# A change to a kernel

A Trainium2 kernel in raw Bass. Each change is traced through the code before it is run; then its result is given, and at the end why.

## The inputs

From the reference program:

~~~python
D_MODEL = 1024
BATCH = 1
SEQ = 512
DEPTH = 2
CTX_LEN = 256
GRID_W = 64
N_EVEN = (DEPTH + 1) // 2
N_ODD = DEPTH // 2
N_MOD = 9
D_FF = 2816
NORM_EPS = 1e-6
NEG_INF = -1e30
ROPE_BASE = 10000.0
NA_HEADS = 8
NA_HD = 64
NA_WIN_H = 8
NA_WIN_W = 16
NA_QB_W = 16
NA_KB_W = NA_QB_W + NA_WIN_W
NA_PROJ = 3 * NA_HEADS * NA_HD
DN_HEADS = 4
DN_DK = 128
DN_DV = 128
DN_CONV = 5
DN_CHUNK = 64
DN_QKV = DN_HEADS * (2 * DN_DK + DN_DV)
DN_PROJ = DN_QKV + DN_HEADS * DN_DV + 4 * DN_HEADS
EVEN_PROJ = NA_PROJ + DN_PROJ
EVEN_MIX_W = NA_HEADS * NA_HD + DN_HEADS * DN_DV
SWA_HEADS = 16
SWA_KV_HEADS = 4
SWA_HD = 64
SWA_WINDOW = 128
SWA_BLOCK = 128
ODD_PROJ = (SWA_HEADS + 2 * SWA_KV_HEADS) * SWA_HD
ODD_MIX_W = SWA_HEADS * SWA_HD
kernel_name = "hybrid_na_deltanet_swa_prefix_dit"
_drawn_inputs = setup_inputs
def setup_inputs(seed: int = 0) -> dict:
    key = jax.random.key(seed)
    ks = jax.random.split(key, 20)
    f32 = jnp.float32
    def nrm(k, shape, fan_in, gain=1.0):
        return jax.random.normal(k, shape, f32) * (gain * fan_in ** -0.5)
    dt = jnp.exp(jax.random.uniform(ks[14], (N_EVEN, 2, DN_HEADS), f32, math.log(1e-3), math.log(1e-1)))
    return {
        "x": jax.random.normal(ks[0], (BATCH, SEQ, D_MODEL), f32),
        "c": jax.random.normal(ks[1], (BATCH, D_MODEL), f32),
        "ctx": jax.random.normal(ks[2], (BATCH, CTX_LEN, D_MODEL), f32),
        "c_ctx": jax.random.normal(ks[3], (D_MODEL,), f32),
        "ada_w": nrm(ks[4], (DEPTH, D_MODEL, N_MOD * D_MODEL), D_MODEL, 0.5),
        "ada_b": 0.02 * jax.random.normal(ks[5], (DEPTH, N_MOD * D_MODEL), f32),
        "norm_g": 1.0 + 0.02 * jax.random.normal(ks[6], (DEPTH, 3, D_MODEL), f32),
        "ffn_w_up": nrm(ks[7], (DEPTH, 2, D_MODEL, 2 * D_FF), D_MODEL),
        "ffn_w_down": nrm(ks[8], (DEPTH, 2, D_FF, D_MODEL), D_FF),
        "even_w_in": nrm(ks[9], (N_EVEN, D_MODEL, EVEN_PROJ), D_MODEL),
        "even_w_out": nrm(ks[10], (N_EVEN, EVEN_MIX_W, D_MODEL), EVEN_MIX_W),
        "na_rpb": 0.1 * jax.random.normal(ks[11], (N_EVEN, NA_HEADS, 2 * NA_WIN_H - 1, 2 * NA_WIN_W - 1), f32),
        "dn_conv_w": nrm(ks[12], (N_EVEN, DN_CONV, DN_QKV), DN_CONV),
        "dn_a_log": jnp.log(jax.random.uniform(ks[13], (N_EVEN, 2, DN_HEADS), f32, 1.0, 16.0)),
        "dn_dt_bias": dt + jnp.log(-jnp.expm1(-dt)),
        "dn_norm_w": 1.0 + 0.02 * jax.random.normal(ks[15], (N_EVEN, DN_DV), f32),
        "odd_w_in": nrm(ks[16], (N_ODD, D_MODEL, ODD_PROJ), D_MODEL),
        "odd_w_out": nrm(ks[17], (N_ODD, ODD_MIX_W, D_MODEL), ODD_MIX_W),
        "swa_sink": jax.random.normal(ks[18], (N_ODD, SWA_HEADS), f32),
        "final_norm_g": 1.0 + 0.02 * jax.random.normal(ks[19], (D_MODEL,), f32),
    }
def setup_inputs(seed=0):
    import zlib
    import numpy as np
    out = dict(_drawn_inputs(seed))
    spreads = {}
    factors = {'norm_g': 7.243,
     'na_rpb': 23.609,
     'dn_norm_w': 8.0,
     'swa_sink': 8.0,
     'final_norm_g': 8.127}
    for name, (base, spread) in spreads.items():
        noise = np.random.default_rng([zlib.crc32(name.encode()), seed]).standard_normal(out[name].shape)
        drawn = base * np.exp(spread * noise) if base else spread * noise
        out[name] = __import__('jax').numpy.asarray(drawn.astype(out[name].dtype))
    for name, factor in factors.items():
        out[name] = (out[name] * factor).astype(out[name].dtype)
    return out
~~~

## The kernel

This version passes the check below. Parts that the changes do not touch are left out, as marked.

~~~python
import numpy as np
import concourse.bass as bass
from concourse import mybir
from contextlib import ExitStack
D = 1024
T_LAT, T_CTX = 512, 256
T = T_LAT + T_CTX
P = 128
KD = D // P
DEPTH = 2
N_MOD = 9
D_FF = 2816
# ... lines 13 to 23 left out
ADA_BUFS = 3
ADA_FIRST = KD
# ... lines 26 to 31 stand in the diff
LATE_NORMS = (0, 1, 2, 3, 4, 5)
TU = T + 2
# ... lines 34 to 40 left out
    for part, n in enumerate(PARTS):
# ... lines 42 to 88 left out
def group_of(u):
    return u // 4 if u < 24 else 6 + (u - 24) // 2
def first_unit(u):
    return 0 if u < 24 else 24
def last_unit(u):
    return 23 if u < 24 else 55
def first_of_group(u):
    return u % (4 if u < 24 else 2) == 0
def last_of_group(u):
    return u % (4 if u < 24 else 2) == (3 if u < 24 else 1)
# ... lines 99 to 105 left out
    both = lambda kind, *r: [(kind, r[0], d, *r[1:]) for d in range(2)]
# ... lines 107 to 141 left out
RESIDUAL = ("down", "out")
# ... lines 143 to 150 left out
def build(nc, a, out, items):
# ... lines 152 to 154 left out
    slot_of = {x: n for n, (x, _, _) in enumerate(slots)}
    slot_at = np.concatenate([[0], np.cumsum([P * k * w for _, k, w in slots])]).tolist()
    number = {x: i for i, x in enumerate(items)}
    plan = ada_plan(items)
# ... lines 159 to 165 stand in the diff
    conv_no = {x: i for i, x in enumerate([x for x in items if x[0] == "proj" and x[2] in ("dq", "dk", "dv")])}
    stage_no = {x: i for i, x in enumerate([x for x in items if x[0] == "proj" and x[2] in ("z", "nq", "nk", "nv")])}
    odd_no = {x: i for i, x in enumerate([x for x in items if x[0] == "proj" and x[1] == 1])}
    pt_act_no = {x: i + 1 for i, x in enumerate([x for x in items if x[0] == "PT" and not 16 <= x[1] < 24])}
    proj_order = [x for x in items if x[0] == "proj" and x[1] == 0]
    res_no = {x: i for i, x in enumerate([x for x in items if x[0] in RESIDUAL])}
    squares = {}
    residuals = []
# ... lines 174 to 179 left out
    norm_items = [x for x in items if x[0] == "norm"]
# ... lines 181 to 189 left out
    with ExitStack() as ctx:
        def sb(name, shape, dt=f32):
            return ctx.enter_context(nc.sbuf_tensor(name, shape, dt))
        def sem(name):
            return ctx.enter_context(nc.semaphore(name))
# ... lines 195 to 198 left out
        ada_w = [sb(f"ada_w{i}", [P, D]) for i in range(ADA_BUFS)]
        cb = sb("cb", [P, 2, D])
        ada_b = sb("ada_b", [P, DEPTH, N_MOD, KD])
        norm_g = sb("norm_g", [P, DEPTH * 3 + 1, KD])
        mod = sb("mod", [P, DEPTH, N_MOD, KD, 2])
        mean_w = sb("mean_w", [P, P])
        ones_w = sb("ones_w", [P, P])
        ident = sb("ident", [P, P])
# ... lines 207 to 212 left out
        c_cols, scale_one = sb("c_cols", [P, KD, 2]), sb("scale_one", [P, KD])
        stats = sb("stats", [P, 2 * T])
        sumsq, std = stats[:, 0:T], stats[:, T:2 * T]
        rstd = sb("rstd", [P, TU])
# ... lines 217 to 220 left out
        def region(name):
            guard = ExitStack()
            return guard, lambda n, shape, dt=f32: guard.enter_context(nc.sbuf_tensor(n, shape, dt))
        guard_u, ub = region("u")
        uh = ub("uh", [P, KD, TU], f32r)
        ul = ub("ul", [P, KD, TU], f32r)
        guard, tb = region("start")
        scale_w = [tb(f"scale_w{i}", [P, D]) for i in range(KD)]
        ada_start = [tb(f"ada_start{i}", [P, D]) for i in range(ADA_FIRST)]
        guard.close()
        guard, fb = region("ffn")
        ah = fb("ah", [P, KD, TU], f32r)
        al = fb("al", [P, KD, TU], f32r)
        ada_product = fb("ada_product", [P, D])
        guard_g, gb = region("gates")
        sg = [gb(f"sg{i}", [P, TU]) for i in range(2)]
        af = [gb(f"af{i}", [P, TU]) for i in range(2)]
# ... lines 238 to 284 left out
        y_out = [raw[k // 2][:, T_LAT * (k % 2):T_LAT * (k % 2) + T_LAT] for k in range(KD)]
# ... lines 286 to 303 left out
        psum = ctx.enter_context(nc.psum_tensor("psum", [P, 4096], f32))
        ident_loaded, const_loaded = sem("ident_loaded"), sem("const_loaded")
        c_cols_loaded, c_rows_loaded, c_rows_ready, terms_loaded = (sem(n) for n in
            "c_cols_loaded c_rows_loaded c_rows_ready terms_loaded".split())
# ... lines 308 to 314 stand in the diff
        ada_summed = sem("ada_summed")
        ada_biased = sem("ada_biased")
        hi_split, lo_split = sem("hi_split"), sem("lo_split")
        product_done = sem("product_done")
        eps_set = sem("eps_set")
        mod_ready = sem("mod_ready")
        squared, sq_summed, std_ready, rstd_ready = sem("squared"), sem("sq_summed"), sem("std_ready"), sem("rstd_ready")
        silu_done, glu_done, a_hi, a_lo = sem("silu_done"), sem("glu_done"), sem("a_hi"), sem("a_lo")
        h_updated = sem("h_updated")
        late_hi, late_lo, shift_hi, shift_lo = sem("late_hi"), sem("late_lo"), sem("shift_hi"), sem("shift_lo")
        ones_set, scaled, conv_biased, ab_biased = sem("ones_set"), sem("scaled"), sem("conv_biased"), sem("ab_biased")
        (conv_centre, conv_tap, convolved, staged, l2_squared, l2_std, l2_inv, l2_done, ab_read, gate_chain, gates_ready,
         cum_read, cum_scaled) = (sem(n) for n in
            "conv_centre conv_tap convolved staged l2_squared l2_std l2_inv l2_done ab_read gate_chain gates_ready cum_read cum_scaled".split())
        (dif_done, decay_ready, em_ready, eq_ready, lmat_done, a_ready, at_ready, qk_ready, x1_ready, y1_ready, n_ready, y_ready,
         x_ready, vb_ready, kd_ready, r_ready, qs_ready, vn_ready, s_ready, o_part, o_ready) = (sem("dn_" + n) for n in
            "dif_done decay_ready em_ready eq_ready lmat_done a_ready at_ready qk_ready x1_ready y1_ready n_ready y_ready x_ready vb_ready kd_ready r_ready qs_ready vn_ready s_ready o_part o_ready".split())
        (o_summed, o_std, o_inv, o_normed, dny_read, dny_hi, dny_lo) = (sem("dn_" + n) for n in
            "o_summed o_std o_inv o_normed y_read y_hi y_lo".split())
        z_loaded = [sem(f"z_loaded{j}") for j in range(len(zt))]
        rows_ready, rows_stored, rows_loaded = sem("rows_ready"), sem("rows_stored"), [sem(f"rows_loaded{d}") for d in range(2)]
        rotate_loaded = sem("rotate_loaded")
        masks_loaded, table_made, bias_made, nv_loaded, nqk_loaded, m8_loaded, rope_loaded = (sem(n) for n in
            "masks_loaded table_made bias_made nv_loaded nqk_loaded m8_loaded rope_loaded".split())
        bias_loaded = [sem(f"bias_loaded{i}") for i in range(3)]
        rpb_loaded, rpb_scaled, rpb_stored, bias_masked, bias_zeroed = (sem(n) for n in
            "rpb_loaded rpb_scaled rpb_stored bias_masked bias_zeroed".split())
        raw_bias_loaded = [sem(f"raw_bias_loaded{i}") for i in range(2)]
        bias_stored = [sem(f"bias_stored{i}") for i in range(2)]
        sink_scaled, sink_set, wmask_loaded = sem("sink_scaled"), sem("sink_set"), sem("wmask_loaded")
        (max_done, neg_max, exp_done, p0_normed, p1_normed, pt_first, pt_act, pt_dve, inv_done, y_hi, y_lo, v_read, odd_read, rope_mul,
         rope_done) = (sem("at_" + n) for n in
# ... lines 347 to 353 stand in the diff
            return 2 * x[1] + x[2]
        def decay_tile(st, d):
# ... lines 356 to 360 left out
        def released(x):
            kind = x[0]
            n = no[kind][x] + 1
            if x in scaled_no:
                return [(scaled, scaled_no[x] + 1)]
            if kind == "start":
                return [(start_gain, KD)]
            if kind in RESIDUAL:
                return [(h_updated, res_no[x] + 1)]
            if kind == "dnV" and x[1] == LAST:
                return [(vb_ready, n)]
            if kind == "dnK":
                return [(r_ready, group(x) - 1), (qs_ready, group(x) - 1)]
            if kind == "S":
                return [(max_done, 2 * x[1] + 2)]
            if kind == "O":
                return [(y_lo, group_of(x[1]) + 1)]
            if kind == "PT":
                return [(pt_dve, n)] + ([(pt_act, pt_act_no[x])] if x in pt_act_no else [])
            if kind == "cum":
                return [(cum_read, 2)]
            if kind == "rows":
                return [(rows_ready, 1)]
            if kind == "dnT":
                return [(at_ready, 2 * n), (qk_ready, n)]
            return [({"norm": std_ready, "l2": l2_std,
                      "cum": cum_read, "dnA": lmat_done, "dnN": n_ready, "dnY": y_ready, "dnX": x_ready, "dnV": kd_ready,
# ... lines 388 to 393 stand in the diff
        for x in items:
            kind = x[0]
            if kind in ("dnA", "dnT"):
                place[x] = (4 + 2 * x[2], 2)
# ... lines 398 to 407 left out
            elif kind == "PT":
                place[x] = (2 if x[1] % 2 else 4, 1 if 16 <= x[1] < 24 else 2)
            elif kind == "O":
                place[x] = (7 if x[1] >= 24 else 6 + group_of(x[1]) % 2, 1)
# ... lines 412 to 418 stand in the diff
                place[x] = {("cum",): (0, 1), ("proj", 0, "nv", 3): (2, 2)}.get(x, (2 * (turn % 4), 2))
                turn += x != ("norm", 0)
        tenants, before = {}, {}
        for x in items:
            banks = range(place[x][0], sum(place[x]))
            if x[0] in ("S", "PT") and wide(x[1]):
                p = x[1] % 2
                banks = PT_BANKS[p] if x[0] == "PT" else SCORE_BANKS[p, 0] + SCORE_BANKS[p, 1]
# ... lines 427 to 436 stand in the diff
        def banks_of(x):
# ... lines 438 to 443 stand in the diff
            if x[0] == "norm":
                return [LAT] if x[1] >= 5 else [LAT, CTX]
# ... lines 446 to 514 left out
        def score_parts(u, a_):
            at = first_score(u, a_)
            for col, n, k in attention(u, a_)[1]:
                cut = min(n, -(at + col) % 512 or n)
                yield at + col, k[:, 0:cut]
                if cut < n:
                    yield at + col + cut, k[:, cut:n]
# ... lines 522 to 537 left out
        def group_bank(x):
            u = x[1]
            return banks_of(x) if u < 24 else banks_of(x)[:, 256 * (u % 4 // 2):256 * (u % 4 // 2) + 256]
        def y_target(t, u):
            b = group_of(u)
            if b < 4:
                return t[:, 0:4, 0:T_LAT].rearrange("p k (r c) -> p k r c", c=GRID_W)[:, :, :, 16 * b:16 * b + 16]
            if b < 6:
                return t[:, 0:4, T_LAT + P * (b - 4):T_LAT + P * (b - 4) + P]
            n, k = divmod(u - 24, KD)
            return t[:, k - 1:k + 1, P * n:P * n + P]
        def y_source(bank, u):
            if u < 16:
                return bank.rearrange("p (k r c) -> p k r c", r=ROWS, c=16)
            return bank.rearrange("p (k q) -> p k q", q=P)
# ... lines 553 to 596 left out
        def _(sp):
            weights_asked = [0]
            def load_raw(last):
                for n in range(weights_asked[0], min(last + 1, len(slots))):
                    _, k, w = slots[n]
                    if n >= RAW_SLOTS:
                        sp.wait_ge(lo_split, n - RAW_SLOTS + 1)
                    src = a["w"][slot_at[n]:slot_at[n + 1]].rearrange("(p c) -> p c", p=P)
                    sp.dma_start(raw[n % RAW_SLOTS][:, 0:k * w], src).then_inc(raw_loaded[n % RAW_SLOTS], 16)
                weights_asked[0] = max(weights_asked[0], last + 1)
# ... lines 607 to 622 stand in the diff
            sp.dma_start(conv_w[:, :, :], a["conv_w"]).then_inc(const_loaded, 16)
            sp.dma_start(rpb_s[0:120, :], a["rpb"]).then_inc(rpb_loaded, 16)
# ... lines 625 to 663 left out
            for x in items:
# ... lines 665 to 739 left out
                if x == ("proj", 1, "k", 0):
                    sp.wait_ge(h_updated, res_no[x_before("proj", 1)] + 1)
                    for dst, src in ((rope_c, "rope_c"), (rope_s, "rope_s"), (rope_p, "rope_p")):
                        sp.dma_start(dst[:, :], a[src]).then_inc(rope_loaded, 16)
# ... lines 744 to 751 stand in the diff
        def _(pool):
            nc.gpsimd.memset(eps[:, :], EPS).then_inc(eps_set, 1)
            nc.gpsimd.memset(rstd[:, 0:1], 1.0).then_inc(ones_set, 1)
            nc.gpsimd.memset(rstd[:, TU - 1:TU], 1.0).then_inc(ones_set, 1)
            done = [FUSED]
            def split_up_to(n_slots):
                while done[0] < min(n_slots, len(slots)):
                    n = done[0]
                    _, k, w = slots[n]
                    pool.wait_ge(lo_split, n)
                    pool.wait_ge(hi_split, n + 1)
                    nc.gpsimd.tensor_tensor(wl[n % SPLIT_SLOTS][:, 0:k * w], raw[n % RAW_SLOTS][:, 0:k * w],
                                            wh[n % SPLIT_SLOTS][:, 0:k * w].bitcast(f32), ALU.subtract).then_inc(lo_split, 1)
                    done[0] += 1
            def norm_heads(u):
                pool.wait_ge(inv_done, u + 1)
                for a_, normed in ((0, p0_normed), (1, p1_normed)):
# ... lines 769 to 774 stand in the diff
                        .then_inc(rpb_scaled, 1)
                if x[0] == "dnA":
# ... lines 777 to 780 left out
                    nc.gpsimd.tensor_tensor(below_tile(x[1], d), decay_tile(x[1], d), over_heads(STRICT[d]), ALU.mult).then_inc(em_ready, 1)
# ... lines 782 to 784 left out
                elif x[0] == "dnT":
                    d, n, b = x[2], group(x), work(x)
                    pool.wait_ge(a_ready, n + 1)
                    nc.gpsimd.tensor_tensor(dX[b][:, :, :], dA[b][:, :, :], over_heads(LEVEL[d]), ALU.mult).then_inc(x1_ready, 1)
# ... lines 789 to 826 left out
        def _(act):
            done = [0]
            def split_up_to(n_slots):
                while done[0] < min(n_slots, len(slots)):
                    n = done[0]
                    _, k, w = slots[n]
                    act.wait_ge(raw_loaded[n % RAW_SLOTS], 16 * (n // RAW_SLOTS + 1))
                    if n >= SPLIT_SLOTS:
                        act.wait_ge(product_done, number[slots[n - SPLIT_SLOTS][0]] + 1)
                    nc.scalar.activation(wh[n % SPLIT_SLOTS][:, 0:k * w], raw[n % RAW_SLOTS][:, 0:k * w],
                                         ACT.Copy).then_inc(hi_split, 1)
                    done[0] += 1
# ... lines 839 to 844 left out
            def exponential(u, a_):
                act.wait_ge(neg_max, u + 1)
                if u >= 24:
                    act.wait_ge(sink_set, u - 23)
                p = prob(u, a_) if u < 24 else prob_o[u % PROBS][:, a_, 0:width(u) + 1]
                nc.scalar.activation(p, p, ACT.Exp, bias=snb[:, u, a_:a_ + 1], scale=float(HD) ** -0.5,
                                     accum_out=sden[:, u, a_:a_ + 1]).then_inc(exp_done, 1)
# ... lines 852 to 869 left out
            def y_high(x):
                u = x[1]
                act.wait_ge(product_done, number[x] + 1)
                dst, src = y_target(uh if u < 24 else ah, u), y_source(group_bank(x), u)
                for k in range(dst.shape[1]):
                    ins = nc.scalar.activation(dst[:, k], src[:, k], ACT.Copy)
                ins.then_inc(y_hi, 1)
# ... lines 877 to 880 left out
            def late_high(x, q):
                m, high = x[1], u_buffers(x[1])[0]
# ... lines 883 to 897 left out
            def finish_product(x):
# ... lines 899 to 901 left out
                parts = pieces(x)
# ... lines 903 to 906 left out
                elif x[0] == "up":
                    g, c = glu_no[x[1:]], x[4]
                    act.wait_ge(glu_done, g + 1)
                    high = a_of(x)[0]
# ... lines 911 to 969 left out
            def gates():
# ... lines 971 to 974 left out
                nc.scalar.activation(ea[:, :], rows[:, 0:8], ACT.Exp).then_inc(gate_chain, 1)
                act.wait_ge(gate_chain, 3)
# ... lines 977 to 994 stand in the diff
                act.wait_ge(start_shift, k + 1)
                shift_high(0, k, uh).then_inc(shift_hi, 1)
                square(0, k)
            for x in items:
                i = number[x]
                split_up_to(sum(number[y] <= i + 2 for y, _, _ in slots))
                if x[0] == "norm":
                    m = norm_no[x]
                    last = segs_of(x)[-1][1]
# ... lines 1004 to 1010 left out
                    nc.scalar.activation(std[:, 0:last], banks_of(x)[:, 0:last], ACT.Sqrt,
                                         bias=eps[:, :]).then_inc(std_ready, 1)
# ... lines 1013 to 1018 stand in the diff
                    if x == ("proj", 0, "nv", 0):
                        split_up_to(slot_of["proj", 0, "nv", 3] + 1)
                        gates()
                elif x[0] == "l2":
# ... lines 1023 to 1026 left out
                    nc.scalar.activation(l2_root, banks_of(x)[:, 0:T], ACT.Sqrt, bias=eps[:, :]).then_inc(l2_std, 1)
# ... lines 1028 to 1079 left out
                elif x[0] == "PT":
                    u = x[1]
                    if x in pt_act_no:
# ... lines 1083 to 1086 left out
                            act.wait_ge(dny_read, STEPS)
                        for c in range(4, 2 * width(u) // P, 4):
# ... lines 1089 to 1098 stand in the diff
                    act.wait_ge(convolved, 12)
                    if j >= 2:
# ... lines 1101 to 1130 left out
        def _(dve):
            def add_square(m, i):
                k = KD * m + i
                dve.wait_ge(squared, k + 1)
                if i == 0:
                    w = segs_of(norm_items[m])[-1][1]
                    nc.vector.tensor_copy(sumsq[:, 0:w], sq[0][:, 0:w]).then_inc(sq_summed, 1)
                else:
                    dve.wait_ge(sq_summed, k)
                    w = segs_of(norm_items[m])[-1][1]
                    nc.vector.tensor_tensor(sumsq[:, 0:w], sumsq[:, 0:w], sq[i % 2][:, 0:w], ALU.add).then_inc(sq_summed, 1)
            def shift_low(m, k):
                high, low = u_buffers(m)
                for v, col in ((0, TU - 1), (1, 0)):
                    ins = nc.vector.tensor_tensor(low[:, k, col:col + 1], mod[:, m // 3, 3 * (m % 3), k, v:v + 1],
                                                  high[:, k, col:col + 1].bitcast(f32), ALU.subtract)
                return ins
            def late_low(x, q):
                m, (high, low) = x[1], u_buffers(x[1])
                if m and q == 0:
                    dve.wait_ge(shift_hi, KD + late_no[m])
                    for k in range(KD):
                        ins = shift_low(m, k)
                    ins.then_inc(shift_lo, 1)
                dve.wait_ge(late_hi, KD * late_no[m] + q + 1)
                for v, (lo, hi) in enumerate((LAT, CTX)):
                    cols = u_cols(lo, hi)
                    ins = nc.vector.scalar_tensor_tensor(out=low[:, q, cols], in0=h[:, q, lo:hi],
                                                         scalar=mod[:, m // 3, 3 * (m % 3) + 1, q, v:v + 1],
                                                         in1=high[:, q, cols].bitcast(f32), op0=ALU.mult, op1=ALU.subtract)
                ins.then_inc(late_lo, 1)
# ... lines 1162 to 1181 left out
            def finish_product(x):
                scale_product(x)
                parts = pieces(x)
                if x[0] == "up":
# ... lines 1186 to 1193 left out
                    high, low = a_of(x)
# ... lines 1195 to 1202 left out
            def conv_taps(c):
# ... lines 1204 to 1206 left out
                for n, j in enumerate((0, 1, 3, 4)):
# ... lines 1208 to 1210 left out
                    for (lo, hi), t, _ in pieces(proj_order[c]):
                        first, last = lo - min(sh, 0), hi - max(sh, 0)
# ... lines 1213 to 1216 left out
            def gates():
# ... lines 1218 to 1221 left out
                nc.vector.scalar_tensor_tensor(out=decay[:, :, :], in0=decay[:, :, :], scalar=-1.0,
                                               in1=ea[:, :].unsqueeze(1).to_broadcast([P, STEPS, 8]),
                                               op0=ALU.mult, op1=ALU.mult).then_inc(gates_ready, 1)
            def start_gains(k):
                dve.wait_ge(start_product_done, k + 1)
# ... lines 1227 to 1234 stand in the diff
                if n:
                    dve.wait_ge(lo_split, n)
                nc.vector.tensor_tensor(wl[n][:, :], raw[n][:, :], wh[n][:, :].bitcast(f32), ALU.subtract).then_inc(lo_split, 1)
            def o_inverses(group, first, last):
                dve.wait_ge(o_std, group + 1)
                nc.vector.reciprocal(oss[:, first:last, :], oss[:, first:last, :]).then_inc(o_inv, 1)
                dve.wait_ge(o_inv, group + 1)
            def o_norms(first, last):
                for j in range(first, last):
                    oa = o_acc[:, DNY[j], :].rearrange("p (h e) -> p h e", e=P)
                    nc.vector.tensor_tensor(oa, oa, oss[:, j, :].unsqueeze(2).to_broadcast([P, 4, P]), ALU.mult).then_inc(o_normed, 1)
            def y_low(j):
                dve.wait_ge(dny_hi, j + 1)
                nc.vector.tensor_tensor(ul[:, 4:8, u_tile(DNY[j])], y_tile(DNY[j]), uh[:, 4:8, u_tile(DNY[j])].bitcast(f32),
                                        ALU.subtract).then_inc(dny_lo, 1)
# ... lines 1250 to 1304 left out
            def decay_difference(st, d):
                b = 2 * (st % 2) + d
                dve.wait_ge(rows_loaded[d], 16 * st)
                nc.vector.tensor_tensor(dE[b][:, :, :], dG[d][:, :, :], per_head(gc, SCAN[d][st], d), ALU.subtract).then_inc(dif_done, 1)
            def ada_chunk(c, between=None):
                layer, t, j = c
                n = ada_no[c]
                if n < ADA_FIRST:
                    dve.wait_ge(start_loaded[n], 16)
                    w, product = ada_start[n], start_product
                else:
                    dve.wait_ge(ada_loaded[n % ADA_BUFS], 16 * ((n - ADA_FIRST - (n - ADA_FIRST) % ADA_BUFS) // ADA_BUFS + 1))
                    w, product = ada_w[n % ADA_BUFS], ada_product
                for v in range(2):
                    if v and between is not None:
                        start_gains(between)
                    if on_dve(n) + v:
                        dve.wait_ge(ada_summed, on_dve(n) + v)
# ... lines 1323 to 1328 stand in the diff
                    y_low(dny_low_at[x])
                    dve.wait_ge(dny_lo, 2)
# ... lines 1331 to 1338 left out
            def ada_term(layer, t):
                m = term_no[layer, t]
                spread_out = lambda v: v.unsqueeze(2).to_broadcast([P, KD, 2])
                dst = mod[:, layer, t, :, :]
                dve.wait_ge(ada_summed, on_dve(ada_no[layer, t, KD - 1] + 1))
                nc.vector.tensor_tensor(dst, dst, spread_out(ada_b[:, layer, t, :]), ALU.add).then_inc(ada_biased, 1)
                dve.wait_ge(ada_biased, m + 1)
                if t % 3 == 1:
                    nc.vector.scalar_tensor_tensor(out=dst, in0=dst, scalar=1.0, in1=spread_out(norm_g[:, 3 * layer + t // 3, :]),
                                                   op0=ALU.add, op1=ALU.mult).then_inc(mod_ready, 1)
                else:
                    nc.vector.tensor_scalar(dst, dst, 1.0 if t in (0, 3, 5, 6) else 0.5, None, ALU.mult).then_inc(mod_ready, 1)
            dve.wait_ge(terms_loaded, 32)
# ... lines 1352 to 1366 stand in the diff
                shift_low(0, k).then_inc(shift_lo, 1)
            add_square(0, KD - 1)
            dve.wait_ge(const_loaded, CONSTS)
            for x in items:
                i = number[x]
                if x[0] == "norm":
                    m = norm_no[x]
                    dve.wait_ge(std_ready, m + 1)
                    if x == final:
                        nc.vector.reciprocal(rstd[:, 0:T_LAT // P], std[:, 0:T_LAT // P]).then_inc(rstd_ready, 1)
# ... lines 1377 to 1383 left out
                        for y in ahead[x[1]]:
                            finish_product(y)
# ... lines 1386 to 1392 stand in the diff
                    if x not in put_off:
                        finish_product(x)
# ... lines 1395 to 1399 left out
                elif x[0] == "abt":
                    dve.wait_ge(product_done, i + 1)
                    nc.vector.tensor_tensor(ab[:, :, :], banks_of(x)[:, 0:96].rearrange("p (t c) -> p t c", c=16),
                                            rows[:, 8:24].unsqueeze(1).to_broadcast([P, STEPS, 16]), ALU.add).then_inc(ab_read, 1)
# ... lines 1404 to 1482 left out
                elif x[0] == "rope":
# ... lines 1484 to 1487 left out
                    dst = sw_k[:, r, 0:T_LAT] if r < 2 else sq_q[:, r - 2, :]
# ... lines 1489 to 1493 left out
                elif x[0] == "S":
# ... lines 1495 to 1504 left out
                    if wide(u) and u % 2 == 0:
                        dve.wait_ge(product_done, number[("S", u + 1)] + 1)
# ... lines 1507 to 1512 left out
                    nc.vector.tensor_scalar(snb[:, u, :], smx[:, u, :], -float(HD) ** -0.5, None, ALU.mult).then_inc(neg_max, 1)
                    if u % 2 == 0 and u > first_unit(u) or u == first_unit(u) + 1:
                        inverse(u - 1)
                elif x[0] == "PT":
                    u = x[1]
                    if u == last_unit(u) - 1:
                        inverse(u + 1)
# ... lines 1520 to 1535 stand in the diff
                        dve.wait_ge(h_updated, res_no[x] - KD + 1)
                    for v, (lo, hi) in enumerate(segs_of(x)):
                        ins = nc.vector.scalar_tensor_tensor(out=h[:, k, lo:hi], in0=banks_of(x)[:, lo:hi],
                                                             scalar=mod[:, x[1], gate_term(x), k, v:v + 1],
                                                             in1=h[:, k, lo:hi], op0=ALU.mult, op1=ALU.add)
# ... lines 1541 to 1547 stand in the diff
                        if q == KD - 1 and norm_items[m] != final:
                            add_square(m, q)
                if x[0] in ("dnN", "dnX") and x[2] == 1:
# ... lines 1551 to 1566 left out
        def _(pe):
            def dense_step(x, k, xh, xl):
                n, pair = slot_of[x], banks_of(x)
# ... lines 1570 to 1596 left out
            for x in items:
                i = number[x]
                pair = banks_of(x)
                for y in before[x]:
                    for signal in released(y):
# ... lines 1602 to 1607 stand in the diff
                        pe.wait_ge(shift_lo, k + 1)
                        for y in fused:
# ... lines 1610 to 1620 left out
                elif x[0] == "norm":
                    if x[1] == 0:
                        pe.wait_ge(const_loaded, CONSTS)
                        pe.wait_ge(ident_loaded, 16)
# ... lines 1625 to 1635 left out
                    for lo, hi in segs_of(x):
                        ins = nc.tensor.matmul(pair[:, lo:hi], mean_w[:, :], sumsq[:, lo:hi], start=True, stop=True)
                    ins.then_inc(product_done, 1)
# ... lines 1639 to 1647 stand in the diff
                    for t in range(STEPS):
                        ins = nc.tensor.transpose(pair[:, 16 * t:16 * t + 16], t_ab[0:16, u_cols(P * t, P * t + P)], ident[0:16, 0:16])
                    ins.then_inc(product_done, 1)
                elif x in slot_of:
                    m = u_source(x)
                    ready = None
                    if x[0] in ("gate", "up", "proj") and fresh_norm[0] != m:
                        fresh_norm[0] = m
                        pe.wait_ge(shift_lo, KD + late_no[m])
# ... lines 1657 to 1660 left out
                    if x[0] == "out" and x[2] == 0:
                        pe.wait_ge(y_lo, 6 if x[1] == 0 else 22)
                        pe.wait_ge(dny_lo, STEPS)
                    src = a_of(x) if x[0] == "down" else u_of(x)
# ... lines 1665 to 1804 left out
                elif x[0] == "S":
                    u = x[1]
                    if u == 0:
# ... lines 1808 to 1814 stand in the diff
                    ins.then_inc(product_done, 1)
                elif x[0] == "PT":
# ... lines 1817 to 1839 left out
def feature_major(v):
    return v.reshape(-1, P, v.shape[-1]).transpose(1, 0, 2)
# ... lines 1842 to 1901 left out
def layouts(inputs, items):
    x = np.concatenate([inputs["x"][0], inputs["ctx"][0]], 0).T
    ada = inputs["ada_w"].reshape(DEPTH, D, N_MOD, KD, P).transpose(0, 2, 3, 4, 1)
    gs = np.concatenate([inputs["norm_g"].reshape(DEPTH * 3, D), inputs["final_norm_g"][None]], 0)
    parts = [feature_major(weight_of(y, n, inputs)).reshape(-1) for n, (y, _, _) in enumerate(weight_slots(items))]
    return {
# ... lines 1908 to 1913 stand in the diff
        "norm_gT": gs.reshape(-1, KD, P).transpose(2, 0, 1),
        "rows": np.concatenate([inputs["dn_a_log"][0].reshape(-1), inputs["dn_dt_bias"][0].reshape(-1), np.zeros(8, np.float32),
                                np.concatenate([inputs["swa_sink"][0][query_heads(t)] for t in range(KD)])])[None],
# ... lines 1917 to 1922 left out
def kernel(**inputs):
    import concourse.bacc as bacc
    from concourse.bass_utils import run_bass_kernel_spmd
    inputs = {k: np.asarray(v) for k, v in inputs.items()}
# ... lines 1927 to 1935 left out
~~~

## The check

Each version is built for the chip and then run in the instruction-level simulator with its race detector on. The run must end, and the outputs must be finite and agree with the reference within bounds. A version can fail by a data race, a semaphore race, a deadlock, NaN or inf, wrong values, a read of memory that it has not written, or a refusal by the build. The simulator fills memory that was never written with NaN and refuses most reads of bytes that still belong to an earlier tile.

## Change 1, to the kernel above

~~~diff
--- before.py
+++ after.py
@@ -26,6 +26,7 @@
 ADA_LAG = 4
 RAW_LEAD = 2
 FUSED = 3
+POOL_OUT = 2
 NEG = -1e30
 PROBS = 4
 V_TILES = 9
@@ -159,7 +160,7 @@
     ada_order = ada_chunks(0, [0]) + [c for i in sorted(plan) for c in plan[i]]
     ada_no = {c: n for n, c in enumerate(ada_order)}
     term_no = {c[:2]: n for n, c in enumerate([c for c in ada_order[ADA_FIRST:] if c[2] == KD - 1])}
-    on_dve = lambda n: 2 * n
+    on_dve = lambda n: 2 * max(n - 1, 0)
     norm_no = {x: i for i, x in enumerate([x for x in items if x[0] == "norm"])}
     glu_no = {x[1:]: i for i, x in enumerate([x for x in items if x[0] == "up"])}
     no = {kind: {x: i for i, x in enumerate([x for x in items if x[0] == kind])} for kind in {x[0] for x in items}}
@@ -308,7 +309,7 @@
         tile_loaded = [sem(f"tile_loaded{i}") for i in range(KD)]
         c_cols_ready, scale_one_set, start_gain, start_shift = (sem(n) for n in
             "c_cols_ready scale_one_set start_gain start_shift".split())
-        start_product_done = sem("start_product_done")
+        start_product_done, shift_product_done = sem("start_product_done"), sem("shift_product_done")
         raw_loaded = [sem(f"raw_loaded{i}") for i in range(RAW_SLOTS)]
         start_loaded = [sem(f"start_loaded{i}") for i in range(ADA_FIRST)]
         ada_loaded = [sem(f"ada_loaded{i}") for i in range(ADA_BUFS)]
@@ -347,7 +348,8 @@
             "max_done neg_max exp_done p0_normed p1_normed pt_first pt_act pt_dve inv_done y_hi y_lo v_read odd_read rope_mul rope_done".split())
         abs_done = sem("dn_abs_done")
         spilled_by = [sem(f"spilled_by{i}") for i in range(2)]
-        out_ready, out_stored = sem("out_ready"), sem("out_stored")
+        out_ready, out_ready_pool, out_stored = sem("out_ready"), sem("out_ready_pool"), sem("out_stored")
+        gained, spread_again, spread_copied = sem("gained"), sem("spread_again"), sem("spread_copied")
         def work(x):
             return 2 * (x[1] % 2) + x[2]
         def group(x):
@@ -388,6 +390,8 @@
                       "dnU": vn_ready, "dnO": o_ready, "dny": dny_read, "vt": v_read, "rope": rope_done, "abt": ab_read}[kind], n)]
         def wide(u):
             return u >= 24 and 0 < (u - 24) // KD < 3
+        def late_bank(u):
+            return wide(u) and wide(u - 3) and u % 2 == 0
         SCORE_BANKS = {(0, 0): (0, 1), (0, 1): (3, 4), (1, 0): (1, 2), (1, 1): (4, 5)}
         PT_BANKS = [(6, 0, 3), (2, 5, 1)]
         place, turn = {}, 0
@@ -412,7 +416,7 @@
             elif x == final:
                 place[x] = (0, 4)
             elif kind == "spread":
-                place[x] = (4, 1)
+                place[x] = (4, 2)
             elif kind in ("vt", "start"):
                 place[x] = (6 if kind == "start" else 4, 2)
             else:
@@ -427,10 +431,12 @@
             before[x] = list(dict.fromkeys(tenants[b] for b in banks if b in tenants and not (x[0] == "S" and tenants[b] == ("S", x[1] - 1))))
             if x[0] == "PT" and wide(x[1]) and x[1] % 2:
                 before[x] = [y for y in before[x] if y[0] != "S"]
+            if x[0] == "S" and late_bank(x[1]):
+                before[x].remove(("PT", x[1] - 3))
             if x[0] == "O":
                 mine = [y for y in before[x] if y[0] == "O" and (y[1] < 24) == (x[1] < 24)]
                 if mine:
-                    before[x] = [("O", 4 * group_of(x[1]) - 5)] if x[1] < 24 else [("O", 24 + 2 * (group_of(x[1]) - 6) - 3)]
+                    before[x] = [("O", 4 * group_of(x[1]) - 5)] if x[1] < 24 else [("O", x[1] - 1)]
                     before[x] = [y for y in before[x] if first_of_group(x[1]) and y in number and (y[1] < 24) == (x[1] < 24)]
                 x = next(("O", u) for u in range(x[1], 56) if last_of_group(u))
             tenants.update({b: x for b in banks})
@@ -438,6 +444,8 @@
             return psum[:, 512 * place[x][0]:512 * sum(place[x])]
         def start_bank(k):
             return banks_of(("start",))[:, 512 * (k % 2):512 * (k % 2) + 2]
+        def shift_bank():
+            return psum[:, 512 * 5:512 * 5 + 2]
         def segs_of(x):
             if x[0] in ("gate", "up", "down"):
                 return segments(x[1], x[2])
@@ -607,16 +615,18 @@
             def load_start(k):
                 sp.dma_start(scale_w[k][:, :], a["scale_w"][k]).then_inc(tile_loaded[k], 16)
                 sp.dma_start(h[:, k, :], a["xT"][:, k, :]).then_inc(tile_loaded[k], 16)
+            def load_ada_start(k):
+                sp.dma_start(ada_start[k][:, :], a["ada_w"][ada_order[k]] if k else a["shift_w"]).then_inc(start_loaded[k], 16)
             load_start(0)
+            load_ada_start(0)
+            load_raw(FUSED - 1)
+            load_start(1)
             sp.dma_start(cb[:, :, :].rearrange("p v d -> p (v d)"), a["c_rows"].to_broadcast([P, 2 * D])).then_inc(c_rows_loaded, 16)
-            for k in range(KD):
-                if k == 1:
-                    load_raw(FUSED - 1)
-                if k:
-                    load_start(k)
-                else:
-                    load_raw(0)
-                sp.dma_start(ada_start[k][:, :], a["ada_w"][ada_order[k]]).then_inc(start_loaded[k], 16)
+            load_ada_start(1)
+            for k in range(2, KD):
+                load_start(k)
+                load_ada_start(k)
+            sp.dma_start(ident[:, :], a["ident"]).then_inc(ident_loaded, 16)
             for dst, src in ((mean_w, "mean_w"), (ones_w, "ones_w"), (dn_w, "dn_w")):
                 sp.dma_start(dst[:, :], a[src]).then_inc(const_loaded, 16)
             sp.dma_start(rows[:, :], a["rows"].to_broadcast([P, 40])).then_inc(const_loaded, 16)
@@ -744,8 +754,11 @@
                     sp.wait_ge(ada_summed, on_dve(len(ada_order)))
                     for i in range(3):
                         sp.dma_start(wmask[i], a[f"wmask{i}"]).then_inc(wmask_loaded, 16)
-            for i in range(KD):
-                sp.wait_ge(out_ready, i + 1)
+            for i in (2, 3, 0, 4, 5, 6, 1, 7):
+                if i < POOL_OUT:
+                    sp.wait_ge(out_ready_pool, i + 1)
+                else:
+                    sp.wait_ge(out_ready, i - POOL_OUT + 1)
                 sp.dma_start(out[i], y_out[i]).then_inc(out_stored, 16)
             sp.wait_ge(out_stored, 16 * KD)
         @block.gpsimd
@@ -769,6 +782,15 @@
                     nc.gpsimd.tensor_scalar(prob(u, a_), prob(u, a_), srec[:, u, a_:a_ + 1], 1.0, ALU.mult, ALU.mult).then_inc(normed, 1)
             for x in items:
                 split_up_to(sum(number[y] <= number[x] + 2 for y, _, _ in slots))
+                if x == ("spread",):
+                    for k in range(POOL_OUT):
+                        pool.wait_ge(h_updated, res_no[residuals[k - KD]] + 1)
+                        nc.gpsimd.tensor_scalar(sg[k][:, 0:T_LAT], h[:, k, 0:T_LAT], norm_g[:, 3 * DEPTH, k:k + 1], 1.0, ALU.mult, ALU.mult) \
+                            .then_inc(gained, 1)
+                    pool.wait_ge(gained, POOL_OUT)
+                    pool.wait_ge(spread_copied, 1)
+                    for k in range(POOL_OUT):
+                        nc.gpsimd.tensor_tensor(y_out[k], sg[k][:, 0:T_LAT], af[0][:, 0:T_LAT], ALU.mult).then_inc(out_ready_pool, 1)
                 if x == ("norm", 0):
                     pool.wait_ge(rpb_loaded, 16)
                     nc.gpsimd.tensor_scalar(rpb_s[0:120, :], rpb_s[0:120, :], float(HD) ** 0.5, 1.0, ALU.mult, ALU.mult) \
@@ -977,18 +999,20 @@
                 nc.scalar.activation(sp_a[:, :, :], sp_e[:, :, :], ACT.Ln, bias=1.0).then_inc(gate_chain, 1)
                 nc.scalar.activation(beta[:, :, :], ab[:, :, 8:16], ACT.Sigmoid).then_inc(gate_chain, 1)
             act.dma_start(c_cols[:, :, :], a["c_cols"]).then_inc(c_cols_loaded, 16)
-            act.dma_start(ident[:, :], a["ident"]).then_inc(ident_loaded, 16)
             act.dma_start(ada_b[:, :, :, :], a["ada_bT"]).then_inc(terms_loaded, 16)
             act.dma_start(norm_g[:, :, :], a["norm_gT"]).then_inc(terms_loaded, 16)
             act.wait_ge(c_cols_loaded, 16)
             nc.scalar.activation(c_cols[:, :, :], c_cols[:, :, :], ACT.Silu).then_inc(c_cols_ready, 1)
             for k in range(KD):
+                if k == 0:
+                    split_up_to(1)
                 act.wait_ge(tile_loaded[k], 32)
                 late_high(norm_items[0], k)
                 if k == 0:
+                    split_up_to(FUSED)
+                if k == 1:
                     act.wait_ge(c_rows_loaded, 16)
                     nc.scalar.activation(cb[:, :, :], cb[:, :, :], ACT.Silu).then_inc(c_rows_ready, 1)
-                    split_up_to(FUSED)
                 if k == KD - 1:
                     act.wait_ge(eps_set, 1)
                     nc.scalar.activation(std[:, 0:1], eps[:, :], ACT.Sqrt)
@@ -1013,6 +1037,9 @@
                     if x[1] in late_no:
                         for y in ahead[x[1]]:
                             finish_product(y)
+                elif x == ("spread",):
+                    act.wait_ge(spread_again, 1)
+                    nc.scalar.activation(af[0][:, 0:T_LAT], banks_of(x)[:, 512:512 + T_LAT], ACT.Copy).then_inc(spread_copied, 1)
                 elif x in scaled_no:
                     if x not in put_off:
                         finish_product(x)
@@ -1089,10 +1116,12 @@
                             n = min(c + 4, 2 * width(u) // P)
                             ins = nc.scalar.activation(probT(u)[:, c:n, :], transposed(u, c, n).rearrange("p (c q) -> p c q", q=P), ACT.Copy)
                         ins.then_inc(pt_act, 1)
-                    b = u + (3 if u % 2 == 0 else 2)
-                    if first_unit(u) + 4 <= b <= last_unit(u):
-                        exponential(b, u % 2)
-                elif x[0] == "O" and last_of_group(x[1]):
+                    if u % 2 == 0 and u > first_unit(u) and last_of_group(u - 1):
+                        y_high(("O", u - 1))
+                    if u % 2 and first_unit(u) + 4 <= u + 2 <= last_unit(u):
+                        exponential(u + 2, 0)
+                        exponential(u + 2, 1)
+                elif x[0] == "O" and x[1] == last_unit(x[1]):
                     y_high(x)
                 if x[0] in ("proj", "l2") and l2_after(x) is not None:
                     j = l2_after(x)
@@ -1227,8 +1256,13 @@
                 nc.vector.tensor_scalar(mod[:, 0, 1, k, :], start_bank(k), scale_one[:, k:k + 1], norm_g[:, 0, k:k + 1],
                                         ALU.add, ALU.mult).then_inc(start_gain, 1)
             def start_shifts(k):
-                dve.wait_ge(ada_summed, on_dve(k + 1))
-                nc.vector.tensor_scalar(mod[:, 0, 0, k, :], mod[:, 0, 0, k, :], ada_b[:, 0, 0, k:k + 1], None,
+                term = mod[:, 0, 0, k, :]
+                if k:
+                    dve.wait_ge(ada_summed, on_dve(k + 1))
+                else:
+                    dve.wait_ge(shift_product_done, 1)
+                    term = shift_bank()
+                nc.vector.tensor_scalar(mod[:, 0, 0, k, :], term, ada_b[:, 0, 0, k:k + 1], None,
                                         ALU.add).then_inc(start_shift, 1)
             def low_split(n):
                 dve.wait_ge(hi_split, n + 1)
@@ -1323,6 +1357,13 @@
                     nc.vector.scalar_tensor_tensor(out=product[:, :], in0=w[:, :], scalar=1.0, in1=cb[:, v, :],
                                                    op0=ALU.mult, op1=ALU.mult,
                                                    accum_out=mod[:, layer, t, j, v:v + 1]).then_inc(ada_summed, 1)
+            def y_lows(u):
+                dve.wait_ge(y_hi, group_of(u) + 1)
+                high, low = (uh, ul) if u < 24 else (ah, al)
+                dst, src, hi = y_target(low, u), y_source(group_bank(("O", u)), u), y_target(high, u)
+                for k in range(dst.shape[1]):
+                    ins = nc.vector.tensor_tensor(dst[:, k], src[:, k], hi[:, k].bitcast(f32), ALU.subtract)
+                ins.then_inc(y_lo, 1)
             def copy_transposed(u):
                 x = ("PT", u)
                 if u == 0:
@@ -1352,15 +1393,21 @@
             nc.vector.tensor_scalar(scale_one[:, :], ada_b[:, 0, 1, :], 1.0, None, ALU.add).then_inc(scale_one_set, 1)
             dve.wait_ge(scale_one_set, 1)
             start_gains(0)
+            low_split(0)
             late_low(norm_items[0], 0)
+            low_split(1)
+            start_shifts(0)
+            low_split(2)
+            dve.wait_ge(shift_hi, 1)
+            shift_low(0, 0).then_inc(shift_lo, 1)
+            start_gains(1)
+            late_low(norm_items[0], 1)
+            add_square(0, 0)
             dve.wait_ge(c_rows_ready, 1)
-            for k in range(KD):
-                ada_chunk(ada_order[k], k or None)
+            for k in range(1, KD):
+                ada_chunk(ada_order[k], k if k > 1 else None)
                 start_shifts(k)
-                if k == 0:
-                    for n in range(FUSED):
-                        low_split(n)
-                else:
+                if k > 1:
                     add_square(0, k - 1)
                     late_low(norm_items[0], k)
                 dve.wait_ge(shift_hi, k + 1)
@@ -1386,7 +1433,7 @@
                 elif x[0] == "spread":
                     dve.wait_ge(product_done, i + 1)
                     dve.wait_ge(lo_split, len(slots))
-                    for k in range(KD):
+                    for k in range(POOL_OUT, KD):
                         nc.vector.scalar_tensor_tensor(out=y_out[k], in0=h[:, k, 0:T_LAT], scalar=norm_g[:, 3 * DEPTH, k:k + 1],
                                                        in1=banks_of(x)[:, 0:T_LAT], op0=ALU.mult, op1=ALU.mult).then_inc(out_ready, 1)
                 elif x in scaled_no:
@@ -1520,16 +1567,15 @@
                     copy_transposed(u)
                     if u % 2 == 0 and u + 2 < last_unit(u):
                         inverse(u + 2)
-                elif x[0] == "O" and last_of_group(x[1]):
-                    u = x[1]
-                    dve.wait_ge(y_hi, group_of(u) + 1)
-                    high, low = (uh, ul) if u < 24 else (ah, al)
-                    dst, src, hi = y_target(low, u), y_source(group_bank(x), u), y_target(high, u)
-                    for k in range(dst.shape[1]):
-                        ins = nc.vector.tensor_tensor(dst[:, k], src[:, k], hi[:, k].bitcast(f32), ALU.subtract)
-                    ins.then_inc(y_lo, 1)
+                    if u % 2 == 0 and u > first_unit(u) and last_of_group(u - 1):
+                        y_lows(u - 1)
+                elif x[0] == "O" and x[1] == last_unit(x[1]):
+                    y_lows(x[1])
                 elif x[0] in RESIDUAL:
                     k = x[-1]
+                    last = x == residuals[-1]
+                    if last:
+                        add_square(squares[x][0], KD - 2)
                     dve.wait_ge(product_done, i + 1)
                     dve.wait_ge(mod_ready, term_no[x[1], gate_term(x)] + 1)
                     if res_no[x] >= KD:
@@ -1541,7 +1587,7 @@
                     ins.then_inc(h_updated, 1)
                     if x in squares:
                         m, q = squares[x]
-                        if q:
+                        if q and not last:
                             add_square(m, q - 1)
                         if norm_items[m][1] in late_no:
                             late_low(norm_items[m], q)
@@ -1602,6 +1648,11 @@
                         pe.wait_ge(*signal)
                 if x == ("start",):
                     start_scale(0)
+                    pe.wait_ge(start_loaded[0], 16)
+                    for q in range(KD):
+                        ins = nc.tensor.matmul(shift_bank(), ada_start[0][:, P * q:P * q + P], c_cols[:, q, :],
+                                               start=q == 0, stop=q == KD - 1)
+                    ins.then_inc(shift_product_done, 1)
                     start_scale(1)
                     for k in range(KD):
                         pe.wait_ge(late_lo, k + 1)
@@ -1639,9 +1690,11 @@
                 elif x[0] == "spread":
                     pe.wait_ge(rstd_ready, len(norm_items))
                     for t in range(T_LAT // P):
-                        ins = nc.tensor.matmul(pair[:, P * t:P * t + P], rstd[:, t:t + 1].to_broadcast([P, P]), ident[:, :],
-                                               start=True, stop=True)
+                        ins = nc.tensor.transpose(pair[:, P * t:P * t + P], rstd[:, t:t + 1].to_broadcast([P, P]), ident[:, :])
                     ins.then_inc(product_done, 1)
+                    for t in range(T_LAT // P):
+                        ins = nc.tensor.transpose(pair[:, 512 + P * t:512 + P * t + P], rstd[:, t:t + 1].to_broadcast([P, P]), ident[:, :])
+                    ins.then_inc(spread_again, 1)
                 elif x[0] == "abt":
                     pe.wait_ge(ab_biased, 1)
                     t_ab = out_tile(("proj", 0, "ab", 0))
@@ -1808,7 +1861,10 @@
                         pe.wait_ge(nqk_loaded, 16 * 8)
                     if u == 24:
                         pe.wait_ge(rope_done, 10)
-                    for parts in zip(score_parts(u, 0), score_parts(u, 1)):
+                    for part, parts in enumerate(zip(score_parts(u, 0), score_parts(u, 1))):
+                        if part == 2 and late_bank(u):
+                            for signal in released(("PT", u - 3)):
+                                pe.wait_ge(*signal)
                         for a_ in range(2):
                             at, k = parts[a_]
                             ins = nc.tensor.matmul(psum[:, at:at + k.shape[1]], attention(u, a_)[0], k, start=True, stop=True)
@@ -1908,6 +1964,7 @@
         "xT": feature_major(x),
         "c_cols": feature_major(np.stack([inputs["c"][0], inputs["c_ctx"]], 1)),
         "c_rows": np.stack([inputs["c"][0], inputs["c_ctx"]]).reshape(1, 2 * D),
+        "shift_w": feature_major(inputs["ada_w"][0][:, 0:P]).reshape(P, D),
         "scale_w": np.stack([feature_major(inputs["ada_w"][0][:, D + P * j:D + P * j + P]).reshape(P, D) for j in range(KD)]),
         "ada_w": ada,
         "ada_bT": inputs["ada_b"].reshape(DEPTH, N_MOD, KD, P).transpose(3, 0, 1, 2),
~~~

### Trace

**Step 1. Hunks in order.**
- `POOL_OUT = 2`. `on_dve(n)` becomes `2 * max(n - 1, 0)`.
- New semaphores: `shift_product_done`, `out_ready_pool`, `gained`, `spread_again`, `spread_copied`.
- `late_bank(u)`. The spread takes banks 4 and 5. An S drops `("PT", u-3)` from `before`. An O from unit 26 up that is first of its group waits for `("O", u-1)`. `shift_bank()` is two columns of bank 5.
- SP: start loads reordered, `shift_w` goes into `ada_start[0]`, `ident` moves here from ACT, output stores reordered.
- Pool: outputs 0 and 1 through `sg`, `af[0]`, `y_out`.
- ACT: start order, spread copy, `exponential` and `y_high` moved.
- DVE: start order, `start_shifts(0)` from PSUM, `y_lows` moved, spread from k = 2, `add_square` of the last residual earlier.
- PE: eight shift matmuls, spread by transposes twice, a late wait inside S.
- Host: `shift_w`.

**Step 2. Ada counts.** Does skipping chunk 0 upset `ada_summed`? Chunk 1 has `on_dve(1) = 0`, so v = 0 has no wait and v = 1 waits for 1. `start_shifts(1)` waits for `on_dve(2) = 2`, both sums of chunk 1. Chunk 7 ends at `on_dve(8) = 14`, and chunk 8 starts by waiting for 14. The numbers match fourteen increments.

**Step 3. Shift product.** `shift_w` is `feature_major` of `[1024, 128]`, hence `[128, 8, 128]` reshaped to `[128, 1024]`. Slice `P*q:P*q+P` holds input block q, and `c_cols[:, q, :]` is the same block after Silu. The result is [128, 2] in fp32, one accumulation group with `start` on q = 0 only. PE waits on `start_loaded[0]`. `c_cols_ready` must be waited for in `start_scale`, whose body is not printed, but `start_scale(0)` reads the same `c_cols` first. DVE adds `ada_b` from PSUM with a [P,1] SBUF scalar after `shift_product_done`; `terms_loaded` 32 was waited for earlier.

**Step 4. Bank 5 at the start.** Three fused products may sit in banks 0–1, 2–3 and 4–5. Could one overwrite the shift result before DVE reads it? Fused work at k = 0 follows `pe.wait_ge(shift_lo, k + 1)`. The first `shift_lo` comes after `dve.wait_ge(shift_hi, 1)`, ACT raises that after `start_shift` 1, and `start_shift` is raised by the instruction that reads bank 5. The read has finished. The scale products use banks 6 and 7.

**Step 5. Start order, searched for a cycle.**
- DVE: gains(0), low_split(0) (needs `hi_split` 1), late_low(0), low_split(1), shifts(0), low_split(2), `shift_hi` 1, gains(1), late_low(1), add_square(0,0), `c_rows_ready`.
- ACT: split 1, late_high(0), splits to 3, shift_high(0), square(0); then k = 1: late_high(1), cb Silu, `start_shift` 2.
- ACT's split 1 needs only `raw_loaded[0]`, which SP issues without a wait. Late_high(1) needs gain 2, which DVE gives before it waits for `c_rows_ready`. Shift 2 comes from chunk 1, after `c_rows_ready`.
- Middle trip k = 2: chunk 2 with gains(2), shifts(2), add_square(0,1), late_low(2). Last trip k = 7 adds square 6, and `add_square(0, 7)` follows the loop. Square 2 reuses `sq[0]`; its sum has been issued by then.
No cycle appears, and `lo_split` still runs 1, 2, 3.

**Step 6. ident.** PE's printed wait `ident_loaded, 16` at norm 0 is the guard; who issues the load does not matter.

**Step 7. O and its evacuation.** For u = 26 the old wait was O(23)'s place in the formula, filtered by side; the new one is O(25), so group 6 must be evacuated. ACT does that at PT(26) and DVE too: `u % 2 == 0 and u > first_unit(u) and last_of_group(u - 1)`. Is that a cycle? ACT's pt copies for 26 precede `y_high(O 25)`, and O(25) needs the copies of PT(25), already issued. O(26) then waits for `y_lo` of group 6. Middle, u = 40: the same with O(39). O(55) and O(23) go through `x[1] == last_unit(x[1])`. For u < 24, groups end at 3, 7, …, 19, and PT(4), …, PT(20) take them, so six signals in all; the units from 24 give sixteen. That totals 22, as `out` expects. Waiting for the previous group also keeps PE from writing bank 7 while it is read, which the Trainium skill's PSUM page calls a collision per bank × quadrant. Items between PT(u) and O(u-1) are not printed.

**Step 8. Exponentials.** Before, odd b got half 0 at PT(b-3) and half 1 at PT(b-2). Now both come at PT(b-2). The last increment for b comes at the same item; first b is `first_unit + 5` both ways. `inverse(b)` at S(b+1) sees no later signal in item order.

**Step 9. late_bank.** Even u from 36 to 46. S(36) takes banks 0, 1, 3, 4; PT(33) takes 2, 5, 1. Only bank 1 is shared. A wide row has 384 + 256 = 640 scores, cut at 512. With a start at bank 0 column 0 the parts are three, the third being columns 512–639 in bank 1. `part == 2` then waits for PT(33) before touching it. Could bank 1 be reached at part 1? That depends on `first_score`, not printed; `SCORE_BANKS` fits an even start at bank 0, and odd units taking the tail of bank 1. `before[x].remove(...)` would raise at build if PT(u-3) were not bank 1's tenant; item order is unseen, though PT odd with bank 1 as its third bank fits.

**Step 10. Spread.** `transpose` of `rstd[:, t:t+1]` broadcast gives out[i, j] = rstd[j], as the matmul did, in fp32 to PSUM. DVE reads bank 4 while PE writes bank 5, and ACT reads bank 5 after `spread_again`: different banks. `place` of width 2 makes `before` cover bank 5.

**Step 11. Pool output.** Pool has no PSUM access, and it reads only `sg`, `h`, `norm_g`, `af[0]` in SBUF. `residuals[k - KD]` is the last group's block k, so `h` is final. Are `sg` and `af[0]` still being read? Their gate and up users precede the down products, which precede those `h_updated` values. `y_out[0]` and `[1]` lie in `raw[0]`; its last subtraction is Pool's own, and `split_up_to` waited for `hi_split`, so ACT's read is over. Pool's own read of `raw[0]` is covered by its wait for `spread_copied`, which comes behind that subtraction through PE and ACT. `gained` 2 and `spread_copied` 1 guard the products.

**Step 12. Stores.** Order 2, 3, 0, 4, 5, 6, 1, 7 waits for `out_ready` 1, 2, pool 1, 3, 4, 5, pool 2, 6. Six DVE increments and two Pool ones match.

**Step 13. Last residual.** `add_square(m, 6)` before product 7 waits for the square of block 6, which ACT makes after `h_updated` of block 6, already raised. `not last` prevents a second one.

**Step 14. Weighing.** No printed line yields a fault. The riskiest new access is S writing bank 1 without the early PT wait, closed by `if part == 2 and late_bank(u)` for the natural layout; the next is the bank 5 shift result, closed by the `shift_lo` wait. The forecast is a pass, with unseen item order and `first_score` as the remaining doubt.

Verdict before the run: it passes the check (chance of passing: 77 in 100).

### Result

The version passed the check. It also gave the right result on a Trainium2 chip.

## Why change 1 passed

A near version failed with a data race:

~~~text
PsumBankConflict: PSUM bank conflict (core 0): PE WRITE(psum) and the earlier Activation READ(psum) both use PSUM bank 7, partitions 0-31, and nothing orders them: the earlier instruction is Activation instruction #1326 and engine PE is only synchronized with Activation instructions through #1324.
Prior Instruction I-5419 : ACT Activation out=[dt.float32r@ah_set+2694:[[6160, 128], [1, 128]]] in=[dt.float32@psum_set+3968:[[4096, 128], [1, 128]], 0, 1, 0] func=ActivationFunctionType.Copy  update:S[at_y_hi]++1
[cut]
~~~

From that version to this one:

~~~diff
--- before.py
+++ after.py
@@ -437,5 +437,5 @@
                 mine = [y for y in before[x] if y[0] == "O" and (y[1] < 24) == (x[1] < 24)]
                 if mine:
-                    before[x] = [("O", 4 * group_of(x[1]) - 5)] if x[1] < 24 else [("O", 24 + 2 * (group_of(x[1]) - 6) - 3)]
+                    before[x] = [("O", 4 * group_of(x[1]) - 5)] if x[1] < 24 else [("O", x[1] - 1)]
                     before[x] = [y for y in before[x] if first_of_group(x[1]) and y in number and (y[1] < 24) == (x[1] < 24)]
                 x = next(("O", u) for u in range(x[1], 56) if last_of_group(u))
~~~

The easiest place to break is PSUM bank 7. Every `O` from unit 24 up uses it, and `group_bank` only alternates 256-column halves, so a new group's write and the old group's evacuation share a bank. The change moves `y_high` for `O(u-1)` behind the `PT(u)` copies on ACT, so PE's wait for those copies no longer implies that the evacuation has run. In the kernel before, `y_high` stood at the `O` item itself; later PT copies probably covered it, but the item order is left out.

The line that keeps it right is `[("O", x[1] - 1)]`, which `released` turns into a `y_lo` wait. The near version kept the old formula. Its message shows ACT reading at `psum_set+3968`, column 384 of bank 7, into `ah_set+2694` = 3 × 770 + 384, which is unit 51. For O(52) the old formula gives O(49), `y_lo` 19; the new one gives O(51), `y_lo` 20. PE was synchronized through #1324 while the read was #1326, which fits two evacuation instructions behind the copies. The PE writer is not named; likely O(52).

The rule, no two engines in one bank × quadrant at once even at different columns, is the PSUM page's, and the message agrees. `y_lo` follows DVE's reads, which follow `y_hi`, so one wait covers both engines.

The trace in hindsight. The forecast was right. Step 7 decided it: it names the new wait on `("O", u-1)`, the evacuation moved to PT(u), and the collision in bank 7 that the wait prevents. It does not say that the old order probably came through the PT copies, and step 14 ranks bank 1 and the bank 5 shift result as riskier. Steps 3, 4, 5, 7, 9 and 11 rested partly on left-out lines: the body of `start_scale`, the fused banks, the reuse of `sq[0]`, the order of items, `first_score` with the row layout, and the last readers of `sg` and `af[0]`. The passes in the check and on the chip settle these doubts for this version, without showing the unseen lines.

To carry over. When the evacuation of a PSUM bank is moved behind another copy on the same engine, check that a wait of the next writer of that bank × quadrant covers the evacuation, even where it writes other columns. A wait that used to cover it through queue order may no longer do so.
